# A change to a kernel

A Trainium2 kernel in Tile for eight cores. Each change is traced through the code before it is run; then its result is given, and at the end why.

## The inputs

From the reference program:

~~~python
D_MODEL = 1024
BATCH = 1
SEQ = 512
DEPTH = 1
N_META = 16
BLOCK_Q = 128
RMS_EPS = 1e-6
MLA_HEADS = 16
MLA_Q_RANK = 256
MLA_KV_RANK = 128
MLA_NOPE_DIM = 64
MLA_ROPE_DIM = 32
MLA_V_DIM = 64
MLA_WIDTH = MLA_HEADS * MLA_V_DIM
MLA_SCALE = 1.0 / math.sqrt(MLA_NOPE_DIM + MLA_ROPE_DIM)
ROPE_THETA = 10000.0
FOX_HEADS = 16
FOX_HEAD_DIM = 64
FOX_WIDTH = FOX_HEADS * FOX_HEAD_DIM
FOX_SCALE = 1.0 / math.sqrt(FOX_HEAD_DIM)
IN_SPLITS = (MLA_Q_RANK, MLA_KV_RANK, MLA_ROPE_DIM, MLA_WIDTH,
             FOX_WIDTH, FOX_WIDTH, FOX_WIDTH, FOX_HEADS, FOX_WIDTH,
             D_MODEL, D_MODEL)
IN_WIDTH = sum(IN_SPLITS)
kernel_name = 'hybrid_mla_fox_gated_merge'
_drawn_inputs = setup_float32
def setup_float32(seed: int = 0) -> dict:
    key = jax.random.key(0)
    ks = jax.random.split(key, 13)
    f32 = jnp.float32
    def gain(k, n):
        return 1.0 + 0.1 * jax.random.normal(k, (DEPTH, n), f32)
    def dense(k, fan_in, fan_out):
        return jax.random.normal(k, (DEPTH, fan_in, fan_out), f32) * fan_in ** -0.5
    return {
        'x': jax.random.normal(ks[0], (BATCH, SEQ, D_MODEL), f32),
        'meta_tokens': jax.random.normal(ks[1], (N_META, D_MODEL), f32),
        'pre_norm_g': gain(ks[2], D_MODEL),
        'w_in': dense(ks[3], D_MODEL, IN_WIDTH),
        'fox_forget_b': jax.random.uniform(ks[4], (DEPTH, FOX_HEADS), f32, 1.0, 4.0),
        'mla_q_norm_g': gain(ks[5], MLA_Q_RANK),
        'mla_kv_norm_g': gain(ks[6], MLA_KV_RANK),
        'w_uq': dense(ks[7], MLA_Q_RANK, MLA_HEADS * (MLA_NOPE_DIM + MLA_ROPE_DIM)),
        'w_ukv': dense(ks[8], MLA_KV_RANK, MLA_HEADS * (MLA_NOPE_DIM + MLA_V_DIM)),
        'w_br_mla': dense(ks[9], MLA_WIDTH, D_MODEL),
        'w_br_fox': dense(ks[10], FOX_WIDTH, D_MODEL),
        'w_out': dense(ks[11], D_MODEL, D_MODEL),
        'post_norm_g': gain(ks[12], D_MODEL),
    }
def setup_float32(seed=0):
    import zlib
    import numpy as np
    out = dict(_drawn_inputs(seed))
    spreads = {}
    factors = {}
    for name, (base, spread) in spreads.items():
        noise = np.random.default_rng([zlib.crc32(name.encode()), seed]).standard_normal(out[name].shape)
        drawn = base * np.exp(spread * noise) if base else spread * noise
        out[name] = __import__('jax').numpy.asarray(drawn.astype(out[name].dtype))
    for name, factor in factors.items():
        out[name] = (out[name] * factor).astype(out[name].dtype)
    return out
def setup_inputs():
    return {k: jnp.asarray(v).astype(jnp.bfloat16) for k, v in setup_float32(0).items()}
~~~

## The kernel

This version passes the check below.

~~~python
import math
import ml_dtypes
import numpy as np
from concourse import bass, bass_isa, mybir
BF = mybir.dt.bfloat16
F32 = mybir.dt.float32
ACT = mybir.ActivationFunctionType
ALU = mybir.AluOpType
AX = mybir.AxisListType
D = 1024
NM = 16
S = 512
L = S + NM
EPS = 1e-6
MLA_SCALE = 1.0 / math.sqrt(96.0)
FOX_SCALE = 0.125
O_LAT, O_ZM, O_FQ, O_FK, O_FV, O_F, O_ZF, O_G = 0, 416, 1440, 2464, 3488, 4512, 4528, 5552
G8 = [list(range(8))]
SHARD = ("core_a", "core_b", "hbm")
def input_shard_spec():
    return {
        "w_uq": (None, None, SHARD),
        "w_ukv": (None, None, SHARD),
        "fox_forget_b": (None, SHARD),
    }
ONES2 = float(np.array([1.0, 1.0], ml_dtypes.bfloat16).view(np.float32)[0])
def _rope_tables():
    half = 16
    inv = 10000.0 ** (-np.arange(half, dtype=np.float64) / half)
    ang = np.arange(L, dtype=np.float64)[:, None] * inv[None, :]
    c, s = np.cos(ang), np.sin(ang)
    ktab = np.concatenate([c, c, -s, s], axis=1).astype(np.float32)
    cq = np.concatenate([c.T, c.T], 0)[:, NM:]
    sq = np.concatenate([-s.T, s.T], 0)[:, NM:]
    qtab = np.concatenate([cq, sq], 0).astype(ml_dtypes.bfloat16)
    return ktab, qtab
def kernel(tc, ins, outs):
    nc = tc.nc
    PE, DVE, SC, GP, SP = nc.tensor, nc.vector, nc.scalar, nc.gpsimd, nc.sync
    out = outs[0]
    x, meta, w_in = ins["x"], ins["meta_tokens"], ins["w_in"]
    ktab_np, qtab_np = _rope_tables()
    ktab_d = nc.inline_tensor(ktab_np, name="ktab_c")
    qtab_d = nc.inline_tensor(qtab_np, name="qtab_c")
    with tc.block(schedule_with_timeline_sim=True):
        with (
            tc.sbuf_pool(name="sb", bufs=1) as sb,
            tc.sbuf_pool(name="wk", bufs=2) as wk,
            tc.psum_pool(name="ps", bufs=2) as ps,
        ):
            def T(shape, dt, name):
                return sb.tile(shape, dt, name=name)
            def pbf(name, tag):
                return ps.tile([128, 1024], BF, name=name, tag=tag, bufs=2)
            def pf(name, tag):
                return ps.tile([128, 512], F32, name=name, tag=tag, bufs=2)
            def behind(ins, other):
                tc.add_manual_dep(ins.ins, other.ins.name,
                                  mybir.DependencyInfo(mybir.DependencyClass.NoSync, mybir.DependencyReason.DATA),
                                  reason="issue order")
            def after(ins, other):
                tc.add_manual_dep(ins.ins, other.ins.name,
                                  mybir.DependencyInfo(mybir.DependencyClass.Sync, mybir.DependencyReason.DATA),
                                  reason="load pacing")
            gl = T([11, 128], BF, "gl")
            SC.dma_start(out=gl[0:8, :], in_=ins["pre_norm_g"][0, :].rearrange("(k p) -> k p", p=128))
            SC.dma_start(out=gl[8:10, :], in_=ins["mla_q_norm_g"][0, :].rearrange("(k p) -> k p", p=128))
            SC.dma_start(out=gl[10:11, :], in_=ins["mla_kv_norm_g"][:, :])
            xb = [T([128, D], BF, f"xb{b}") for b in range(4)]
            xo = T([80, D], BF, "xo")
            for b in range(4):
                SP.dma_start(out=xb[b][:], in_=x[0, 128 * b:128 * (b + 1), :])
            SP.dma_start(out=xo[64:80, :], in_=meta[:, :])
            pid = SP.partition_id()
            w_v = w_in[0].rearrange("(k p) n -> p k n", p=128)
            def wload(name, off, n):
                t = T([128, 8, n], BF, name)
                return t, SP.dma_start(out=t[:], in_=w_v[:, :, bass.ds(pid * n + off, n)])
            wfv = T([128, 8, 130], BF, "wfv")
            SP.dma_start(out=wfv[:, :, 0:128], in_=w_v[:, :, bass.ds(pid * 128 + O_FV, 128)])
            SP.dma_start(out=wfv[:, :, 128:130], in_=w_v[:, :, bass.ds(pid * 2 + O_F, 2)])
            fb = T([128, 2], BF, "fb")
            SP.dma_start(out=fb[:], in_=ins["fox_forget_b"][0:1, :].broadcast_to([128, 2]))
            SP.dma_start(out=xo[0:64, :], in_=x[0, bass.ds(pid * 64, 64), :])
            wlat = T([128, 8, 416], BF, "wlat")
            for h in range(2):
                SP.dma_start(out=wlat[:, 4 * h:4 * h + 4, :], in_=w_v[:, 4 * h:4 * h + 4, 0:416])
            ktab = T([80, 64], F32, "ktab")
            SP.dma_start(out=ktab[64:80, :], in_=ktab_d[0:NM, :])
            SP.dma_start(out=ktab[0:64, :], in_=ktab_d[bass.ds(pid * 64 + NM, 64), :])
            wfk, _ = wload("wfk", O_FK, 128)
            wfq, _ = wload("wfq", O_FQ, 128)
            wz = T([128, 8, 256], BF, "wz")
            SP.dma_start(out=wz[:, :, 128:256], in_=w_v[:, :, bass.ds(pid * 128 + O_ZF, 128)])
            SP.dma_start(out=wz[:, :, 0:128], in_=w_v[:, :, bass.ds(pid * 128 + O_ZM, 128)])
            wuq_r = T([128, 2, 192], BF, "wuq_r")
            SP.dma_start(out=wuq_r[:], in_=ins["w_uq"][0].rearrange("(k p) n -> p k n", p=128))
            wukv = T([128, 2, 128], BF, "wukv")
            for w in range(2):
                SP.dma_start(out=wukv[:, w, :].rearrange("p (h c) -> p h c", h=2),
                             in_=ins["w_ukv"][0].rearrange("p (h w c) -> p h w c", h=2, w=2)[:, :, w, :])
            qtab = T([128, 2, S], BF, "qtab")
            for h in range(2):
                SP.dma_start(out=qtab[64 - 64 * h:128 - 64 * h, h, :], in_=qtab_d[:, :])
            wg, _ = wload("wg", O_G, 256)
            held = []
            wbr = {}
            for nm in ("w_br_fox", "w_br_mla", "w_out"):
                wbr[nm] = T([128, 8, D], BF, nm)
                v = ins[nm][0].rearrange("(k p) n -> p k n", p=128)
                for h in range(8):
                    held.append(SP.dma_start(out=wbr[nm][:, h, :], in_=v[:, h, :]))
            wout = wbr["w_out"]
            gbc = T([128, 256], BF, "gbc")
            xr = T([128, 2, 256], BF, "xr")
            for j in range(4):
                held.append(SP.dma_start(out=gbc[32 * j:32 * j + 32, :],
                            in_=ins["post_norm_g"][0:1, 256 * j:256 * j + 256].broadcast_to([32, 256])))
                held.append(SP.dma_start(out=xr[32 * j:32 * j + 32, :, :],
                                         in_=x[0, bass.ds(pid * 64, 64), 256 * j:256 * j + 256]
                                         .rearrange("(c t) f -> t c f", c=2)))
            for i in range(4, len(held)):
                after(held[i], held[i - 4])
            SC.preload_act_table_set("natural_log_exp_and_others")
            ident = T([128, 128], BF, "ident")
            DVE.memset(ident[:], 1.0)
            GP.affine_select(out=ident[:], in_=ident[:], pattern=[[1, 128]], compare_op=ALU.is_equal, fill=0.0,
                             base=0, channel_multiplier=-1)
            W = T([128, 384], F32, "W")
            DVE.memset(W[:], 1.0)
            GP.affine_select(out=W[:], in_=W[:], pattern=[[1, 384]], compare_op=ALU.is_equal, fill=0.0,
                             base=-128, channel_multiplier=-1)
            identf = W[:, 128:256]
            warm = T([128, 512], BF, "warm")
            DVE.memset(warm[:].bitcast(F32), ONES2)
            wp = pf("warm", "o")
            for _ in range(7):
                PE.matmul(wp[:], lhsT=warm[:, 0:128], rhs=warm[:], start=True, stop=True)
            tri = T([128, L], BF, "tri")
            DVE.memset(tri[:].bitcast(F32), ONES2)
            GP.affine_select(out=tri[:], in_=tri[:], pattern=[[1, L]], compare_op=ALU.is_ge, fill=0.0,
                             base=0, channel_multiplier=-1)
            quad = T([128, 4, 32], F32, "quad")
            DVE.tensor_reduce(out=quad[:, 0, :], in_=W[:, 128:256].rearrange("p (q j) -> p j q", q=4), axis=AX.X, op=ALU.add)
            DVE.tensor_copy(out=quad[:, 1:4, :], in_=quad[:, 0:1, :].to_broadcast([128, 3, 32]))
            epst = T([128, 1], F32, "epst")
            DVE.memset(epst[:], EPS)
            KF = [T([128, L], BF, f"KF{h}") for h in range(2)]
            QF = [T([128, S], BF, f"QF{h}") for h in range(2)]
            KM = [T([128, L], BF, f"KM{h}") for h in range(2)]
            QM = [T([128, S], BF, f"QM{h}") for h in range(2)]
            VF = T([128, 5, 2, 65], BF, "VF")
            VM = T([128, 5, 2, 65], BF, "VM")
            LF = T([128, 5, 65], BF, "LF")
            PT = {(br, h): T([128, 6 * S], BF, f"P{br}{h}") for br in "fm" for h in range(2)}
            P = {k: t[:, 0:5 * S].rearrange("p (k c) -> p k c", k=5) for k, t in PT.items()}
            own0 = [(0, 64), (64, 128)]
            aug = [(64, 128), (0, 64)]
            for h in range(2):
                a, b = aug[h]
                DVE.memset(KF[h][a:b, :].bitcast(F32), ONES2)
                DVE.memset(QF[h][a:b, :], 0.0)
            DVE.memset(VF[:, :, :, 64:65], 2.0)
            GP.memset(qtab[0:64, 0, :], 1.0)
            GP.memset(qtab[64:128, 1, :], 1.0)
            DVE.memset(VM[:, :, :, 64:65], 2.0)
            DVE.memset(LF[:], 0.0)
            ss = T([128, 4], F32, "ss")
            sso = T([80, 1], F32, "sso")
            sqa = T([128, D], BF, "sqa")
            sqd = T([128, D], BF, "sqd")
            def square(b, src, n, eng, dst):
                if eng == "A":
                    return SC.activation(out=sqa[0:n, :], in_=src[0:n, :], func=ACT.Square, accum_out=dst)
                return DVE.scalar_tensor_tensor(out=sqd[0:n, :], in0=src[0:n, :], scalar=1.0, in1=src[0:n, :],
                                                op0=ALU.mult, op1=ALU.mult, accum_out=dst)
            square(0, xb[0], 128, "A", ss[:, 0:1])
            square(2, xb[2], 128, "A", ss[:, 2:3])
            gT = T([128, 11], F32, "gT")
            gp = pbf("gp", "mm")
            PE.transpose(gp[:, 0:11], gl[:], ident[0:11, 0:11])
            gcp = DVE.tensor_copy(out=gT[:], in_=gp[:, 0:11])
            def power(name, src, n, c):
                t = T([128, c], F32, name + "l")
                SC.activation(out=t[0:n, :], in_=src, func=ACT.Ln)
                r = T([128, c], F32, name)
                last = SC.activation(out=r[0:n, :], in_=t[0:n, :], func=ACT.Exp, scale=-0.5)
                return r, last
            uT = T([128, 8, L], BF, "uT")
            uo = T([128, 8, 80], BF, "uo")
            firstD = lastD = None
            for pr in range(2):
                for hf in range(2):
                    tp = pbf(f"tp{pr}{hf}", "w" if pr == 0 else "s")
                    for kk in range(4):
                        k = 4 * hf + kk
                        for b in range(2):
                            PE.transpose(tp[:, 256 * kk + 128 * b:256 * kk + 128 * b + 128],
                                         xb[2 * pr + b][:, 128 * k:128 * k + 128], ident[:])
                    c0 = NM + 256 * pr
                    for kk in range(4):
                        k = 4 * hf + kk
                        if hf == 0:
                            lastD = DVE.tensor_scalar(out=uT[:, k, c0:c0 + 256], in0=tp[:, 256 * kk:256 * kk + 256],
                                              scalar1=gT[:, k:k + 1], scalar2=None, op0=ALU.mult)
                            if pr == 0:
                                firstD = lastD
                        else:
                            lastA = SC.activation(out=uT[:, k, c0:c0 + 256], in_=tp[:, 256 * kk:256 * kk + 256], func=ACT.Copy,
                                          scale=gT[:, k:k + 1])
            tp = pbf("tpo", "mm")
            for k in range(8):
                PE.transpose(tp[:, 80 * k:80 * k + 80], xo[0:80, 128 * k:128 * k + 128], ident[0:80, 0:80])
            DVE.tensor_tensor(out=uo[:], in0=tp[:, 0:640].rearrange("p (k t) -> p k t", k=8),
                              in1=gT[:, 0:8].unsqueeze(2).to_broadcast([128, 8, 80]), op=ALU.mult)
            GP.tensor_copy(out=uT[:, :, 0:NM], in_=uo[:, :, 64:80])
            behind(square(1, xb[1], 128, "D", ss[:, 1:2]), firstD)
            behind(square(3, xb[3], 128, "D", ss[:, 3:4]), lastD)
            behind(square(4, xo, 80, "A", sso[:]), lastA)
            mcol = T([128, 4], F32, "mcol")
            DVE.tensor_scalar(out=mcol[:], in0=ss[:], scalar1=1.0 / D, scalar2=EPS, op0=ALU.mult, op1=ALU.add)
            r6 = T([128, 6], F32, "r6")
            DVE.memset(r6[:], 0.0)
            lcol = T([128, 4], F32, "lcol")
            SC.activation(out=lcol[:], in_=mcol[:], func=ACT.Ln)
            SC.activation(out=r6[:, 1:5], in_=lcol[:], func=ACT.Exp, scale=-0.5)
            rcol = r6[:, 1:5]
            mown = T([80, 1], F32, "mown")
            DVE.tensor_scalar(out=mown[:], in0=sso[:], scalar1=1.0 / D, scalar2=EPS, op0=ALU.mult, op1=ALU.add)
            rown, _ = power("rown", mown[:], 80, 1)
            mo = T([80, 2], F32, "mo")
            meps = T([80, 1], F32, "meps")
            DVE.tensor_scalar(out=meps[:], in0=mown[:], scalar1=EPS, scalar2=None, op0=ALU.mult)
            R = T([128, L], F32, "R")
            rps0 = pf("rps0", "s")
            rps1 = pf("rps1", "s")
            PE.matmul(rps1[:, 0:NM], lhsT=rown[0:80, 0:1].to_broadcast([80, 128]), rhs=W[0:80, 192:208], start=True,
                      stop=True)
            PE.matmul(rps1[:, 64:69], lhsT=W[:, 112:240], rhs=r6[:, 1:6], start=True, stop=False)
            PE.matmul(rps1[:, 64:69], lhsT=W[:, 240:368], rhs=r6[:, 0:5], start=False, stop=False)
            rlast = PE.matmul(rps1[:, 64:65], lhsT=W[0:80, 192:320], rhs=rown[0:80, 0:1], start=False, stop=True)
            rp = T([128, 5], F32, "rp")
            DVE.tensor_copy(out=rp[:], in_=rps1[:, 64:69])
            DVE.tensor_copy(out=R[:, 0:NM], in_=rps1[:, 0:NM])
            rhalf = T([128, 4], F32, "rhalf")
            DVE.tensor_scalar(out=rhalf[:], in0=rcol[:], scalar1=0.5, scalar2=None, op0=ALU.mult)
            fl = T([128, 5, 2], F32, "fl")
            DVE.memset(fl[:, 4, :], 0.0)
            late = []
            for g in range(2):
                vps = pf(f"vps{g}", "mm")
                kts = (1, 2, 3) if g == 0 else (4, 0)
                for j, kt in enumerate(kts):
                    n = 128 if kt < 4 else 16
                    for k in range(8):
                        PE.matmul(vps[0:n, 130 * j:130 * j + 130], lhsT=uT[:, k, 128 * kt:128 * kt + n], rhs=wfv[:, k, :],
                                  start=k == 0, stop=k == 7)
                for j, kt in enumerate(kts):
                    n = 128 if kt < 4 else 16
                    DVE.scalar_tensor_tensor(out=fl[0:n, kt, :], in0=vps[0:n, 130 * j + 128:130 * j + 130],
                                             scalar=rp[0:n, kt:kt + 1], in1=fb[0:n, :], op0=ALU.mult, op1=ALU.add)
                for j, kt in enumerate(kts):
                    n = 128 if kt < 4 else 16
                    vv = vps[0:n, 130 * j:130 * j + 128].rearrange("p (h c) -> p h c", h=2)
                    vf = SC.activation(out=VF[0:n, kt, :, 0:64], in_=vv, func=ACT.Copy, scale=rp[0:n, kt:kt + 1])
                    if g == 1:
                        late.append(vf)
            flf = fl[:].rearrange("p a b -> p (a b)")
            ab = T([128, 10], F32, "ab")
            SC.activation(out=ab[:], in_=flf, func=ACT.Abs)
            SC.activation(out=ab[:], in_=ab[:], func=ACT.Exp, scale=-1.0)
            lfa = SC.activation(out=ab[:], in_=ab[:], func=ACT.Ln, bias=1.0)
            lf = T([128, 10], F32, "lf")
            DVE.scalar_tensor_tensor(out=lf[:], in0=flf, scalar=0.0, in1=ab[:], op0=ALU.min, op1=ALU.subtract)
            lfv = lf[:].rearrange("p (a b) -> p a b", b=2)
            lh = T([128, 5, 4], BF, "lh")
            DVE.tensor_copy(out=lh[:, :, 0:2], in_=lfv)
            lfl = DVE.tensor_tensor(out=lh[:, :, 2:4], in0=lfv, in1=lh[:, :, 0:2], op=ALU.subtract)
            DVE.tensor_copy(out=LF[:, :, 64:65], in_=lfv[:, :, 0:1])
            DVE.tensor_copy(out=LF[:, :, 0:1], in_=lfv[:, :, 1:2])
            lat = pf("lat", "o")
            for k in range(8):
                PE.matmul(lat[0:80, 0:416], lhsT=uo[:, k, :], rhs=wlat[:, k, :], start=k == 0, stop=k == 7)
            ln = T([80, 512], BF, "ln")
            lsq = wk.tile([128, 256], BF, name="lsq", tag="lsq", bufs=1)
            sq_ = T([80, 2], F32, "lss")
            SC.activation(out=lsq[0:80, :], in_=lat[0:80, 0:256], func=ACT.Square, accum_out=sq_[:, 0:1])
            SC.activation(out=lsq[0:80, 0:128], in_=lat[0:80, 256:384], func=ACT.Square, accum_out=sq_[:, 1:2])
            for j, n in ((0, 256), (1, 128)):
                DVE.scalar_tensor_tensor(out=mo[:, j:j + 1], in0=sq_[:, j:j + 1], scalar=1.0 / n, in1=meps[:],
                                         op0=ALU.mult, op1=ALU.add)
            ro, lro = power("ro", mo[:], 80, 2)
            kt1 = T([80, 32], F32, "kt1")
            kt2 = T([80, 32], F32, "kt2")
            DVE.scalar_tensor_tensor(out=kt1[:], in0=lat[0:80, 384:416], scalar=rown[0:80, :], in1=ktab[:, 0:32], op0=ALU.mult,
                                     op1=ALU.mult)
            DVE.scalar_tensor_tensor(out=kt2[:, 0:16], in0=lat[0:80, 400:416], scalar=rown[0:80, :], in1=ktab[:, 32:48], op0=ALU.mult,
                                     op1=ALU.mult)
            DVE.scalar_tensor_tensor(out=kt2[:, 16:32], in0=lat[0:80, 384:400], scalar=rown[0:80, :], in1=ktab[:, 48:64], op0=ALU.mult,
                                     op1=ALU.mult)
            DVE.tensor_tensor(out=ln[:, 384:512].rearrange("p (r c) -> p r c", r=4),
                              in0=kt1[:].unsqueeze(1).to_broadcast([80, 4, 32]),
                              in1=kt2[:].unsqueeze(1).to_broadcast([80, 4, 32]), op=ALU.add)
            DVE.tensor_scalar(out=ln[:, 0:256], in0=lat[0:80, 0:256], scalar1=ro[0:80, 0:1], scalar2=None, op0=ALU.mult)
            DVE.tensor_scalar(out=ln[:, 256:384], in0=lat[0:80, 256:384], scalar1=ro[0:80, 1:2], scalar2=None, op0=ALU.mult)
            kps = pf("kps", "w")
            kpm = pf("kpm", "o")
            for k in range(8):
                km = PE.matmul(kps[:], lhsT=wfk[:, k, :], rhs=uT[:, k, NM:L], start=k == 0, stop=k == 7)
                behind(km, rlast)
            for k in range(8):
                PE.matmul(kpm[:, 0:NM], lhsT=wfk[:, k, :], rhs=uT[:, k, 0:NM], start=k == 0, stop=k == 7)
            for b in range(4):
                PE.matmul(rps0[:, 128 * b:128 * b + 128], lhsT=r6[:, b + 1:b + 2].to_broadcast([128, 128]), rhs=identf,
                          start=True, stop=True)
            behind(SC.copy(out=R[:, NM:L], in_=rps0[:]), lfa)
            for vf in late:
                behind(vf, lfa)
            for h in range(2):
                a, b = own0[h]
                ke = DVE.tensor_tensor(out=KF[h][a:b, NM:L], in0=kps[a:b, :], in1=R[a:b, NM:L], op=ALU.mult)
                behind(ke, lfl)
                ke = DVE.tensor_tensor(out=KF[h][a:b, 0:NM], in0=kpm[a:b, 0:NM], in1=R[a:b, 0:NM], op=ALU.mult)
                behind(ke, lfl)
            cps = pf("cps", "o")
            ones = tri[:, 400:528]
            for kt in range(5):
                n = 128 if kt < 4 else 16
                for t in range(kt + 1):
                    m = 128 if t < 4 else 16
                    mk = tri[0:m, 0:n] if t == kt else ones[0:m, 0:n]
                    PE.matmul(cps[0:n, 4 * kt:4 * kt + 4], lhsT=mk, rhs=lh[0:m, t, :], start=t == 0, stop=t == kt)
            ncum = T([128, 5, 2], F32, "ncum")
            ctmp = T([128, 5, 2], F32, "ctmp")
            for (p0, p1, a, b) in ((0, 128, 0, 4), (0, 16, 4, 5)):
                cv = cps[p0:p1, 4 * a:4 * b].rearrange("p (k c) -> p k c", c=4)
                DVE.tensor_copy(out=ctmp[p0:p1, a:b, :], in_=cv[:, :, 0:2])
                DVE.scalar_tensor_tensor(out=ncum[p0:p1, a:b, :], in0=cv[:, :, 2:4], scalar=-1.0, in1=ctmp[p0:p1, a:b, :],
                                         op0=ALU.mult, op1=ALU.subtract)
            rps = pf("rps", "mm")
            for kt in range(5):
                n = 128 if kt < 4 else 16
                qs = max(0, 128 * kt - NM)
                toff = NM if kt == 0 else 0
                PE.matmul(rps[0:65, qs:S], lhsT=LF[0:n, kt, :], rhs=tri[0:n, toff:toff + S - qs], start=kt == 0,
                          stop=kt == 4)
            qps = pf("qps", "w")
            for k in range(8):
                PE.matmul(qps[:], lhsT=wfq[:, k, :], rhs=uT[:, k, NM:L], start=k == 0, stop=k == 7)
            tpl = pbf("tpl", "o")
            for c in range(4):
                PE.transpose(tpl[:, 80 * c:80 * c + 80], ln[:, 128 * c:128 * c + 128], ident[0:80, 0:80])
            lat_tx = T([128, 4, 64], BF, "lat_tx")
            lat_m = T([128, 4, NM], BF, "lat_m")
            tv = tpl[:, 0:320].rearrange("p (c t) -> p c t", c=4)
            DVE.tensor_tensor(out=lat_tx[:, 0:3, :], in0=tv[:, 0:3, 0:64],
                              in1=gT[:, 8:11].unsqueeze(2).to_broadcast([128, 3, 64]), op=ALU.mult)
            DVE.tensor_copy(out=lat_tx[:, 3, :], in_=tv[:, 3, 0:64])
            DVE.tensor_tensor(out=lat_m[:, 0:3, :], in0=tv[:, 0:3, 64:80],
                              in1=gT[:, 8:11].unsqueeze(2).to_broadcast([128, 3, NM]), op=ALU.mult)
            DVE.tensor_copy(out=lat_m[:, 3, :], in_=tv[:, 3, 64:80])
            lat_rx = T([128, 8, 256], BF, "lat_rx")
            with tc.collective(replica_groups=G8, shared_outs=[lat_rx[:]], sems=1, stream="lat") as cc:
                (rs_,) = cc.sems
                inc = cc.remote_dma_broadcast_einops(lat_rx[:], lat_tx[:].rearrange("p c t -> p (c t)"), remote_sem=rs_,
                                                     repeat="R p f -> S p R f")
                cc.wait_inc(rs_, inc, acquire=[lat_rx[:]])
            lrx = lat_rx[:].rearrange("p r (c t) -> p r c t", c=4)
            for h in range(2):
                a, b = own0[h]
                DVE.tensor_tensor(out=QF[h][a:b, :], in0=qps[a:b, :], in1=R[a:b, NM:L], op=ALU.mult)
            SC.activation(out=QF[0][64:65, :], in_=rps[64:65, :], func=ACT.Copy, scale=1.0 / FOX_SCALE)
            qrow = SC.activation(out=QF[1][0:1, :], in_=rps[0:1, :], func=ACT.Copy, scale=1.0 / FOX_SCALE)
            pre = SC.preload_act_table_set("exp_and_others")
            behind(pre, qrow)
            behind(pre, lro)
            szt = T([128, 4, 256], F32, "szt")
            rsum = T([128, 4, 4], F32, "rsum")
            og = {br: T([128, 4, 128], BF, "og" + br) for br in "fm"}
            otx = T([128, 2, S], BF, "otx")
            orx = T([128, 16, 64], BF, "orx")
            def scores(br, h, Q, K, scale):
                p = P[(br, h)]
                GP.memset(PT[(br, h)][:, S:S + 4 * 640].rearrange("p (k c) -> p k c", c=640)[:, :, 0:112], 0.0)
                for kt in range(5):
                    n = 128 if kt < 4 else 16
                    qs = max(0, 128 * kt - NM)
                    sp = pf(f"s{br}{h}{kt}", "s")
                    last_s[0] = PE.matmul(sp[0:n, 0:S - qs], lhsT=K[:, 128 * kt:128 * kt + n], rhs=Q[:, qs:S], start=True,
                                          stop=True)
                    bias = ncum[0:n, kt, h:h + 1] if br == "f" else 0.0
                    SC.activation(out=p[0:n, kt, qs:S], in_=sp[0:n, 0:S - qs], func=ACT.Exp, scale=scale, bias=bias)
                    w = 112 if kt == 0 else n
                    GP.affine_select(out=p[0:n, kt, qs:qs + w], in_=p[0:n, kt, qs:qs + w], pattern=[[1, w]],
                                     compare_op=ALU.is_ge, fill=0.0, base=NM if kt == 0 else 0, channel_multiplier=-1)
            vcount = []
            last_s = [None]
            def values(br, h, V, zoff, idx, tag="o"):
                p = P[(br, h)]
                op = pf(f"o{br}{h}{len(vcount)}", tag)
                vcount.append(0)
                for qb in range(4):
                    for kt in range(qb + 2):
                        n = 128 if kt < 4 else 16
                        PE.matmul(op[:, 65 * qb:65 * qb + 65], lhsT=p[0:n, kt, 128 * qb:128 * qb + 128],
                                  rhs=V[0:n, kt, h, :], start=kt == 0, stop=kt == qb + 1)
                ov = op[:, 0:260].rearrange("p (q c) -> p q c", c=65)
                DVE.reciprocal(out=rsum[:, idx, :], in_=ov[:, :, 64])
                for qb in range(4):
                    DVE.scalar_tensor_tensor(out=og[br][:, qb, 64 * h:64 * h + 64], in0=ov[:, qb, 0:64],
                                             scalar=rsum[:, idx, qb:qb + 1], in1=szt[:, qb, zoff + 64 * h:zoff + 64 * h + 64],
                                             op0=ALU.mult, op1=ALU.mult)
            onesc = T([128, 1], F32, "onesc")
            DVE.memset(onesc[:], 1.0)
            lot = [None]
            ltp = [None]
            flag = T([1, 1], mybir.dt.int32, "flag")
            SF = T([128, S], F32, "SF")
            SM = T([128, S], F32, "SM")
            ST = T([128, 5, S], F32, "ST")
            def turn(tag, brs):
                for i, br in enumerate(brs):
                    tp = pbf("tpg" + br + tag, tag)
                    for qb in range(4):
                        ltp[0] = PE.transpose(tp[:, 128 * qb:128 * qb + 128], og[br][:, qb, :], ident[:])
                    lot[0] = DVE.tensor_copy(out=otx[:, "fm".index(br), :], in_=tp[:, 0:512])
            def guard():
                sv = rsum[:].rearrange("p a b -> p (a b)")
                cl = T([128, 16], F32, "cl")
                ok = T([128, 16], F32, "ok")
                cnt = T([128, 1], F32, "cnt")
                DVE.tensor_scalar(out=cl[:], in0=sv, scalar1=1e-30, scalar2=1e20, op0=ALU.max, op1=ALU.min)
                DVE.scalar_tensor_tensor(out=ok[:], in0=cl[:], scalar=1.0, in1=sv, op0=ALU.mult, op1=ALU.is_equal,
                                         accum_out=cnt[:])
                fp = pf("flg", "mm")
                PE.matmul(fp[0:1, 0:1], lhsT=cnt[:], rhs=onesc[:], start=True, stop=True)
                DVE.tensor_copy(out=flag[:], in_=fp[0:1, 0:1])
                turn("mm", "m")
            def again(last_gate):
                fv = nc.values_load(flag[0:1, 0:1], min_val=0, max_val=2048,
                                    engines=[mybir.EngineType.PE, mybir.EngineType.DVE, mybir.EngineType.Activation,
                                             mybir.EngineType.Pool])
                with tc.If(fv != 2048):
                    for br, h in (("f", 0), ("f", 1), ("m", 0), ("m", 1)):
                        Q, K, V, scale, zoff, i0 = ((QF, KF, VF, FOX_SCALE, 128, 0) if br == "f" else
                                                    (QM, KM, VM, MLA_SCALE, 0, 2))
                        for kt in range(5):
                            n = 128 if kt < 4 else 16
                            qs = max(0, 128 * kt - NM)
                            sp = pf(f"t{br}{h}{kt}", "s")
                            behind(PE.matmul(sp[0:n, 0:S - qs], lhsT=K[h][:, 128 * kt:128 * kt + n], rhs=Q[h][:, qs:S],
                                             start=True, stop=True), last_gate)
                            bias = ncum[0:n, kt, h:h + 1] if br == "f" else 0.0
                            DVE.memset(ST[:, kt, :], -1e30)
                            if br == "f":
                                DVE.tensor_scalar(out=ST[0:n, kt, qs:S], in0=sp[0:n, 0:S - qs], scalar1=scale, scalar2=bias,
                                                  op0=ALU.mult, op1=ALU.add)
                            else:
                                DVE.tensor_scalar(out=ST[0:n, kt, qs:S], in0=sp[0:n, 0:S - qs], scalar1=scale, scalar2=None,
                                                  op0=ALU.mult)
                            w = 112 if kt == 0 else n
                            GP.affine_select(out=ST[0:n, kt, qs:qs + w], in_=ST[0:n, kt, qs:qs + w], pattern=[[1, w]],
                                             compare_op=ALU.is_ge, fill=-1e30, base=NM if kt == 0 else 0,
                                             channel_multiplier=-1)
                        DVE.tensor_tensor(out=SM[:], in0=ST[:, 0, :], in1=ST[:, 1, :], op=ALU.max)
                        for kt in (2, 3, 4):
                            DVE.tensor_tensor(out=SM[:], in0=SM[:], in1=ST[:, kt, :], op=ALU.max)
                        GP.partition_all_reduce(SF[:], SM[:], 128, bass_isa.ReduceOp.max)
                        for kt in range(5):
                            n = 128 if kt < 4 else 16
                            qs = max(0, 128 * kt - NM)
                            DVE.tensor_tensor(out=ST[0:n, kt, qs:S], in0=ST[0:n, kt, qs:S], in1=SF[0:n, qs:S],
                                              op=ALU.subtract)
                            SC.activation(out=P[(br, h)][0:n, kt, qs:S], in_=ST[0:n, kt, qs:S], func=ACT.Exp)
                        values(br, h, V, zoff, i0 + h, "s")
                    turn("s", "fm")
            def ship():
                after(held[20], lot[0])
                with tc.collective(replica_groups=G8, shared_outs=[orx[:]], sems=1, stream="o") as cc:
                    (rs_,) = cc.sems
                    inc = cc.remote_dma_broadcast_einops(orx[:].rearrange("p (r b) t -> p r b t", r=8),
                                                         otx[:].rearrange("p b (s t) -> p b s t", s=8),
                                                         remote_sem=rs_, rearrange="R p b S t -> S p R b t")
                    cc.wait_inc(rs_, inc, acquire=[orx[:]])
            scores("f", 0, QF[0], KF[0], FOX_SCALE)
            wuq = T([128, 2, 2, 128], BF, "wuq")
            for dst, src, h in (((0, 64), 0, 0), ((64, 96), 64, 0), ((96, 112), 80, 0), ((112, 128), 64, 0),
                                ((0, 32), 160, 1), ((32, 48), 176, 1), ((48, 64), 160, 1), ((64, 128), 96, 1)):
                n = dst[1] - dst[0]
                GP.tensor_copy(out=wuq[:, :, h, dst[0]:dst[1]], in_=wuq_r[:, :, src:src + n])
            ckv = T([128, L], BF, "ckv")
            GP.tensor_copy(out=ckv[:, 0:NM], in_=lat_m[:, 2, :])
            DVE.tensor_copy(out=ckv[:, NM:L].rearrange("p (r t) -> p r t", r=8), in_=lrx[:, :, 2, :])
            for h in range(2):
                a, b = aug[h]
                GP.tensor_copy(out=KM[h][a:b, 0:NM], in_=lat_m[a:b, 3, :])
                GP.tensor_copy(out=KM[h][a:b, NM:L].rearrange("p (r t) -> p r t", r=8), in_=lrx[a:b, :, 3, :])
            def qup(h):
                qp = pf(f"qp{h}", "mm")
                for c in range(2):
                    PE.matmul(qp[:], lhsT=wuq[:, c, h, :], rhs=lrx[:, :, c, :], start=c == 0, stop=c == 1)
                DVE.tensor_tensor(out=QM[h][:], in0=qp[:], in1=qtab[:, h, :], op=ALU.mult)
            qup(0)
            knp = pf("knp", "o")
            wk_n = wukv[:, 0, :]
            PE.matmul(knp[:], lhsT=wk_n, rhs=ckv[:, NM:L], start=True, stop=True)
            knm = pf("knm", "mm")
            PE.matmul(knm[:, 0:NM], lhsT=wk_n, rhs=ckv[:, 0:NM], start=True, stop=True)
            for h in range(2):
                a, b = own0[h]
                if h == 1:
                    SC.copy(out=KM[h][a:b, NM:L], in_=knp[a:b, :])
                else:
                    DVE.tensor_copy(out=KM[h][a:b, NM:L], in_=knp[a:b, :])
                DVE.tensor_copy(out=KM[h][a:b, 0:NM], in_=knm[a:b, 0:NM])
            qup(1)
            vmp = pf("vmp", "mm")
            vmt = pf("vmt", "mm")
            for kt in range(5):
                n = 128 if kt < 4 else 16
                dst = vmp[:, 128 * kt:128 * kt + 128] if kt < 4 else vmt[0:n, 0:128]
                PE.matmul(dst, lhsT=ckv[:, 128 * kt:128 * kt + n], rhs=wukv[:, 1, :], start=True, stop=True)
            DVE.tensor_copy(out=VM[:, 0:4, :, 0:64], in_=vmp[:].rearrange("p (k h c) -> p k h c", k=4, h=2))
            DVE.tensor_copy(out=VM[0:16, 4, :, 0:64], in_=vmt[0:16, 0:128].rearrange("p (h c) -> p h c", h=2))
            scores("f", 1, QF[1], KF[1], FOX_SCALE)
            scores("m", 0, QM[0], KM[0], MLA_SCALE)
            scores("m", 1, QM[1], KM[1], MLA_SCALE)
            for g in range(2):
                zp = pf(f"zp{g}", "w")
                for j in range(2):
                    qb = 2 * g + j
                    for k in range(8):
                        PE.matmul(zp[:, 256 * j:256 * j + 256], lhsT=uT[:, k, NM + 128 * qb:NM + 128 * qb + 128],
                                  rhs=wz[:, k, :], start=k == 0, stop=k == 7)
                th = wk.tile([128, 512], F32, name=f"th{g}", tag="th", bufs=2)
                for j in range(2):
                    SC.activation(out=th[:, 256 * j:256 * j + 256], in_=zp[:, 256 * j:256 * j + 256], func=ACT.Tanh,
                                  scale=rhalf[:, 2 * g + j:2 * g + j + 1])
                DVE.scalar_tensor_tensor(out=szt[:, 2 * g:2 * g + 2, :].rearrange("p a b -> p (a b)"), in0=th[:], scalar=1.0,
                                         in1=zp[:], op0=ALU.add, op1=ALU.mult)
                GP.tensor_tensor(out=szt[:, 2 * g:2 * g + 2, :], in0=szt[:, 2 * g:2 * g + 2, :],
                                 in1=rcol[:, 2 * g:2 * g + 2].unsqueeze(2).to_broadcast([128, 2, 256]), op=ALU.mult)
            values("f", 0, VF, 128, 0)
            values("f", 1, VF, 128, 1)
            turn("mm", "f")
            values("m", 0, VM, 0, 2)
            values("m", 1, VM, 0, 3)
            guard()
            gtx = T([128, 2, S], BF, "gtx")
            grx = T([128, 16, 64], BF, "grx")
            gps = [pf(f"gps{j}", "w") for j in range(2)]
            for j in range(2):
                for k in range(8):
                    gm = PE.matmul(gps[j][:], lhsT=wg[:, k, 128 * j:128 * j + 128], rhs=uT[:, k, NM:L], start=k == 0,
                                   stop=k == 7)
                    behind(gm, last_s[0] if j == 0 and k < 6 else ltp[0])
            again(gm)
            for j in range(2):
                th = wk.tile([128, 512], F32, name=f"tg{j}", tag="th", bufs=2)
                behind(DVE.tensor_tensor(out=th[:], in0=gps[j][:], in1=R[:, NM:L], op=ALU.mult), lot[0])
                last_tanh = SC.activation(out=gtx[:, j, :], in_=th[:], func=ACT.Tanh, scale=0.5)
            ship()
            with tc.collective(replica_groups=G8, shared_outs=[grx[:]], sems=1, stream="g") as cc:
                (rs_,) = cc.sems
                inc = cc.remote_dma_broadcast_einops(grx[:].rearrange("p (r j) t -> p r j t", r=8),
                                                     gtx[:].rearrange("p j (s t) -> p j s t", s=8), remote_sem=rs_,
                                                     rearrange="R p j S t -> S p R j t")
                cc.wait_inc(rs_, inc, acquire=[grx[:]])
            pre = SC.preload_act_table_set("natural_log_exp_and_others")
            behind(pre, last_tanh)
            def ybranch(br, w, hf):
                yp = pf(f"y{br}{hf}", "s" if br == "f" else "o")
                for c in range(4):
                    ct = 4 * hf + c
                    for k in range(8):
                        PE.matmul(yp[:, 64 * c:64 * c + 64], lhsT=w[:, k, 128 * ct:128 * ct + 128],
                                  rhs=orx[:, 2 * k + "fm".index(br), :], start=k == 0, stop=k == 7)
                return yp[:, 0:256].rearrange("p (c t) -> p c t", c=4)
            uf = T([128, 8, 64], F32, "uf")
            um = T([128, 8, 64], F32, "um")
            mT = T([128, 8, 64], BF, "mT")
            for hf in range(2):
                yv = ybranch("f", wbr["w_br_fox"], hf)
                a, b = 4 * hf, 4 * hf + 4
                DVE.scalar_tensor_tensor(out=uf[:, a:b, :], in0=grx[:, 8 + a:8 + b, :], scalar=1.0, in1=yv, op0=ALU.add,
                                         op1=ALU.mult)
            for hf in range(2):
                yv = ybranch("m", wbr["w_br_mla"], hf)
                a, b = 4 * hf, 4 * hf + 4
                DVE.scalar_tensor_tensor(out=um[:, a:b, :], in0=grx[:, a:b, :], scalar=1.0, in1=yv, op0=ALU.add,
                                         op1=ALU.mult)
                DVE.tensor_tensor(out=mT[:, a:b, :], in0=uf[:, a:b, :], in1=um[:, a:b, :], op=ALU.add)
            mg = [T([128, 256], F32, f"mg{c}") for c in range(2)]
            ftx = [T([128, 256], BF, f"ftx{c}") for c in range(2)]
            frx = [T([128, 8, 256], BF, f"frx{c}") for c in range(2)]
            for c in range(2):
                xp = pf(f"xp{c}", "w")
                for k in range(8):
                    for j in range(4):
                        PE.matmul(xp[32 * j:32 * j + 32, 0:256], lhsT=mT[:, k, 32 * c:32 * c + 32],
                                  rhs=wout[:, k, 256 * j:256 * j + 256], start=k == 0, stop=k == 7,
                                  tile_position=(0, 32 * j))
                sqx = T([128, 256], BF, f"sqx{c}")
                fss = T([128, 1], F32, f"fss{c}")
                SC.activation(out=sqx[:], in_=xp[:, 0:256], func=ACT.Square, scale=0.5, accum_out=fss[:])
                DVE.scalar_tensor_tensor(out=mg[c][:], in0=xp[:, 0:256], scalar=0.5, in1=gbc[:], op0=ALU.mult,
                                         op1=ALU.mult)
                fsp = pf(f"fsp{c}", "mm")
                PE.matmul(fsp[:, 0:1], lhsT=quad[:].rearrange("p a b -> p (a b)"), rhs=fss[:], start=True, stop=True)
                rl = T([128, 1], F32, f"rl{c}")
                SC.activation(out=rl[:], in_=fsp[:, 0:1], func=ACT.Ln, scale=1.0 / D, bias=epst[:])
                rr = T([128, 1], F32, f"rr{c}")
                SC.activation(out=rr[:], in_=rl[:], func=ACT.Exp, scale=-0.5)
                DVE.scalar_tensor_tensor(out=ftx[c][:], in0=mg[c][:], scalar=rr[:], in1=xr[:, c, :], op0=ALU.mult,
                                         op1=ALU.add)
                ov = out[0].rearrange("(r c t) (j f) -> c j t r f", c=2, t=32, j=4)
                for e in range(2):
                    a, b = 64 * e, 64 * e + 64
                    with tc.collective(replica_groups=G8, shared_outs=[frx[c][a:b]], sems=1, stream=f"fin{c}{e}") as cc:
                        (rs_,) = cc.sems
                        inc = cc.remote_dma_broadcast_einops(frx[c][a:b], ftx[c][a:b], remote_sem=rs_,
                                                             repeat="R p f -> S p R f")
                        cc.wait_inc(rs_, inc, acquire=[frx[c][a:b]])
                    for j in (2 * e, 2 * e + 1):
                        (SP if j % 2 == 0 else SC).dma_start(out=ov[c, j], in_=frx[c][32 * j:32 * j + 32, :, :])
~~~

## The check

Each version is built for the chip and then run in the instruction-level simulator with its race detector on. The run must end, and the outputs must be finite and agree with the reference within bounds. A version can fail by a data race, a semaphore race, a deadlock, NaN or inf, wrong values, a read of memory that it has not written, or a refusal by the build. The simulator fills memory that was never written with NaN and refuses most reads of bytes that still belong to an earlier tile. Tile gives a tile its slot at its first write; tiles of one tag take their slots in the order in which the code first writes them, while other ready work may be reordered; a deadlock over slots is found when the kernel is built.

## Change 1, to the kernel above

~~~diff
--- before.py
+++ after.py
@@ -71,8 +71,10 @@
             for b in range(4):
                 SP.dma_start(out=xb[b][:], in_=x[0, 128 * b:128 * (b + 1), :])
             SP.dma_start(out=xo[64:80, :], in_=meta[:, :])
+            w_v = w_in[0].rearrange("(k p) n -> p k n", p=128)
+            wlat = T([128, 8, 416], BF, "wlat")
+            SP.dma_start(out=wlat[:, 0:4, :], in_=w_v[:, 0:4, 0:416])
             pid = SP.partition_id()
-            w_v = w_in[0].rearrange("(k p) n -> p k n", p=128)
             def wload(name, off, n):
                 t = T([128, 8, n], BF, name)
                 return t, SP.dma_start(out=t[:], in_=w_v[:, :, bass.ds(pid * n + off, n)])
@@ -82,9 +84,7 @@
             fb = T([128, 2], BF, "fb")
             SP.dma_start(out=fb[:], in_=ins["fox_forget_b"][0:1, :].broadcast_to([128, 2]))
             SP.dma_start(out=xo[0:64, :], in_=x[0, bass.ds(pid * 64, 64), :])
-            wlat = T([128, 8, 416], BF, "wlat")
-            for h in range(2):
-                SP.dma_start(out=wlat[:, 4 * h:4 * h + 4, :], in_=w_v[:, 4 * h:4 * h + 4, 0:416])
+            SP.dma_start(out=wlat[:, 4:8, :], in_=w_v[:, 4:8, 0:416])
             ktab = T([80, 64], F32, "ktab")
             SP.dma_start(out=ktab[64:80, :], in_=ktab_d[0:NM, :])
             SP.dma_start(out=ktab[0:64, :], in_=ktab_d[bass.ds(pid * 64 + NM, 64), :])
@@ -209,8 +209,10 @@
                             lastA = SC.activation(out=uT[:, k, c0:c0 + 256], in_=tp[:, 256 * kk:256 * kk + 256], func=ACT.Copy,
                                           scale=gT[:, k:k + 1])
             tp = pbf("tpo", "mm")
+            tpos = []
             for k in range(8):
-                PE.transpose(tp[:, 80 * k:80 * k + 80], xo[0:80, 128 * k:128 * k + 128], ident[0:80, 0:80])
+                tpo = PE.transpose(tp[:, 80 * k:80 * k + 80], xo[0:80, 128 * k:128 * k + 128], ident[0:80, 0:80])
+                tpos.append(tpo)
             DVE.tensor_tensor(out=uo[:], in0=tp[:, 0:640].rearrange("p (k t) -> p k t", k=8),
                               in1=gT[:, 0:8].unsqueeze(2).to_broadcast([128, 8, 80]), op=ALU.mult)
             GP.tensor_copy(out=uT[:, :, 0:NM], in_=uo[:, :, 64:80])
@@ -253,8 +255,11 @@
                 for j, kt in enumerate(kts):
                     n = 128 if kt < 4 else 16
                     for k in range(8):
-                        PE.matmul(vps[0:n, 130 * j:130 * j + 130], lhsT=uT[:, k, 128 * kt:128 * kt + n], rhs=wfv[:, k, :],
+                        vm_ = PE.matmul(vps[0:n, 130 * j:130 * j + 130], lhsT=uT[:, k, 128 * kt:128 * kt + n], rhs=wfv[:, k, :],
                                   start=k == 0, stop=k == 7)
+                if g == 0:
+                    for t in tpos:
+                        behind(t, vm_)
                 for j, kt in enumerate(kts):
                     n = 128 if kt < 4 else 16
                     DVE.scalar_tensor_tensor(out=fl[0:n, kt, :], in0=vps[0:n, 130 * j + 128:130 * j + 130],
@@ -322,6 +327,25 @@
                 behind(ke, lfl)
                 ke = DVE.tensor_tensor(out=KF[h][a:b, 0:NM], in0=kpm[a:b, 0:NM], in1=R[a:b, 0:NM], op=ALU.mult)
                 behind(ke, lfl)
+            tpl = pbf("tpl", "o")
+            for c in range(4):
+                PE.transpose(tpl[:, 80 * c:80 * c + 80], ln[:, 128 * c:128 * c + 128], ident[0:80, 0:80])
+            lat_tx = T([128, 4, 64], BF, "lat_tx")
+            lat_m = T([128, 4, NM], BF, "lat_m")
+            tv = tpl[:, 0:320].rearrange("p (c t) -> p c t", c=4)
+            DVE.tensor_tensor(out=lat_tx[:, 0:3, :], in0=tv[:, 0:3, 0:64],
+                              in1=gT[:, 8:11].unsqueeze(2).to_broadcast([128, 3, 64]), op=ALU.mult)
+            DVE.tensor_copy(out=lat_tx[:, 3, :], in_=tv[:, 3, 0:64])
+            DVE.tensor_tensor(out=lat_m[:, 0:3, :], in0=tv[:, 0:3, 64:80],
+                              in1=gT[:, 8:11].unsqueeze(2).to_broadcast([128, 3, NM]), op=ALU.mult)
+            DVE.tensor_copy(out=lat_m[:, 3, :], in_=tv[:, 3, 64:80])
+            lat_rx = T([128, 8, 256], BF, "lat_rx")
+            with tc.collective(replica_groups=G8, shared_outs=[lat_rx[:]], sems=1, stream="lat") as cc:
+                (rs_,) = cc.sems
+                inc = cc.remote_dma_broadcast_einops(lat_rx[:], lat_tx[:].rearrange("p c t -> p (c t)"), remote_sem=rs_,
+                                                     repeat="R p f -> S p R f")
+                cc.wait_inc(rs_, inc, acquire=[lat_rx[:]])
+            lrx = lat_rx[:].rearrange("p r (c t) -> p r c t", c=4)
             cps = pf("cps", "o")
             ones = tri[:, 400:528]
             for kt in range(5):
@@ -347,25 +371,6 @@
             qps = pf("qps", "w")
             for k in range(8):
                 PE.matmul(qps[:], lhsT=wfq[:, k, :], rhs=uT[:, k, NM:L], start=k == 0, stop=k == 7)
-            tpl = pbf("tpl", "o")
-            for c in range(4):
-                PE.transpose(tpl[:, 80 * c:80 * c + 80], ln[:, 128 * c:128 * c + 128], ident[0:80, 0:80])
-            lat_tx = T([128, 4, 64], BF, "lat_tx")
-            lat_m = T([128, 4, NM], BF, "lat_m")
-            tv = tpl[:, 0:320].rearrange("p (c t) -> p c t", c=4)
-            DVE.tensor_tensor(out=lat_tx[:, 0:3, :], in0=tv[:, 0:3, 0:64],
-                              in1=gT[:, 8:11].unsqueeze(2).to_broadcast([128, 3, 64]), op=ALU.mult)
-            DVE.tensor_copy(out=lat_tx[:, 3, :], in_=tv[:, 3, 0:64])
-            DVE.tensor_tensor(out=lat_m[:, 0:3, :], in0=tv[:, 0:3, 64:80],
-                              in1=gT[:, 8:11].unsqueeze(2).to_broadcast([128, 3, NM]), op=ALU.mult)
-            DVE.tensor_copy(out=lat_m[:, 3, :], in_=tv[:, 3, 64:80])
-            lat_rx = T([128, 8, 256], BF, "lat_rx")
-            with tc.collective(replica_groups=G8, shared_outs=[lat_rx[:]], sems=1, stream="lat") as cc:
-                (rs_,) = cc.sems
-                inc = cc.remote_dma_broadcast_einops(lat_rx[:], lat_tx[:].rearrange("p c t -> p (c t)"), remote_sem=rs_,
-                                                     repeat="R p f -> S p R f")
-                cc.wait_inc(rs_, inc, acquire=[lat_rx[:]])
-            lrx = lat_rx[:].rearrange("p r (c t) -> p r c t", c=4)
             for h in range(2):
                 a, b = own0[h]
                 DVE.tensor_tensor(out=QF[h][a:b, :], in0=qps[a:b, :], in1=R[a:b, NM:L], op=ALU.mult)
@@ -382,17 +387,25 @@
             def scores(br, h, Q, K, scale):
                 p = P[(br, h)]
                 GP.memset(PT[(br, h)][:, S:S + 4 * 640].rearrange("p (k c) -> p k c", c=640)[:, :, 0:112], 0.0)
-                for kt in range(5):
-                    n = 128 if kt < 4 else 16
-                    qs = max(0, 128 * kt - NM)
-                    sp = pf(f"s{br}{h}{kt}", "s")
-                    last_s[0] = PE.matmul(sp[0:n, 0:S - qs], lhsT=K[:, 128 * kt:128 * kt + n], rhs=Q[:, qs:S], start=True,
-                                          stop=True)
-                    bias = ncum[0:n, kt, h:h + 1] if br == "f" else 0.0
-                    SC.activation(out=p[0:n, kt, qs:S], in_=sp[0:n, 0:S - qs], func=ACT.Exp, scale=scale, bias=bias)
-                    w = 112 if kt == 0 else n
-                    GP.affine_select(out=p[0:n, kt, qs:qs + w], in_=p[0:n, kt, qs:qs + w], pattern=[[1, w]],
-                                     compare_op=ALU.is_ge, fill=0.0, base=NM if kt == 0 else 0, channel_multiplier=-1)
+                for kts in ((0,), (1,), (2, 3, 4)):
+                    sp = pf(f"s{br}{h}{kts[0]}", "s")
+                    c = 0
+                    cols = []
+                    for kt in kts:
+                        n = 128 if kt < 4 else 16
+                        qs = max(0, 128 * kt - NM)
+                        last_s[0] = PE.matmul(sp[0:n, c:c + S - qs], lhsT=K[:, 128 * kt:128 * kt + n], rhs=Q[:, qs:S],
+                                              start=True, stop=True)
+                        cols.append(c)
+                        c += S - qs
+                    for kt, c in zip(kts, cols):
+                        n = 128 if kt < 4 else 16
+                        qs = max(0, 128 * kt - NM)
+                        bias = ncum[0:n, kt, h:h + 1] if br == "f" else 0.0
+                        SC.activation(out=p[0:n, kt, qs:S], in_=sp[0:n, c:c + S - qs], func=ACT.Exp, scale=scale, bias=bias)
+                        w = 112 if kt == 0 else n
+                        GP.affine_select(out=p[0:n, kt, qs:qs + w], in_=p[0:n, kt, qs:qs + w], pattern=[[1, w]],
+                                         compare_op=ALU.is_ge, fill=0.0, base=NM if kt == 0 else 0, channel_multiplier=-1)
             vcount = []
             last_s = [None]
             def values(br, h, V, zoff, idx, tag="o"):
@@ -505,7 +518,7 @@
             wk_n = wukv[:, 0, :]
             PE.matmul(knp[:], lhsT=wk_n, rhs=ckv[:, NM:L], start=True, stop=True)
             knm = pf("knm", "mm")
-            PE.matmul(knm[:, 0:NM], lhsT=wk_n, rhs=ckv[:, 0:NM], start=True, stop=True)
+            kn = PE.matmul(knm[:, 0:NM], lhsT=wk_n, rhs=ckv[:, 0:NM], start=True, stop=True)
             for h in range(2):
                 a, b = own0[h]
                 if h == 1:
@@ -530,8 +543,10 @@
                 for j in range(2):
                     qb = 2 * g + j
                     for k in range(8):
-                        PE.matmul(zp[:, 256 * j:256 * j + 256], lhsT=uT[:, k, NM + 128 * qb:NM + 128 * qb + 128],
-                                  rhs=wz[:, k, :], start=k == 0, stop=k == 7)
+                        zm = PE.matmul(zp[:, 256 * j:256 * j + 256], lhsT=uT[:, k, NM + 128 * qb:NM + 128 * qb + 128],
+                                       rhs=wz[:, k, :], start=k == 0, stop=k == 7)
+                        if g == 1:
+                            behind(zm, kn)
                 th = wk.tile([128, 512], F32, name=f"th{g}", tag="th", bufs=2)
                 for j in range(2):
                     SC.activation(out=th[:, 256 * j:256 * j + 256], in_=zp[:, 256 * j:256 * j + 256], func=ACT.Tanh,
~~~

### Trace

1. The hunks in diff order.
 - a. `wlat` is allocated earlier. Its first half load moves before `pid`, its second half stays at the old place, and `w_v` moves up.
 - b. The eight `tpo` transposes (PSUM tag "mm") are collected in `tpos`.
 - c. In the `vps` loop, `vm_` names the matmul. At `g == 0` every item of `tpos` gets `behind(t, vm_)`.
 - d. The `tpl` transposes (tag "o"), `lat_tx`, `lat_m` and the "lat" collective move before `cps` (tag "o"); the old copy goes.
 - e. `scores` groups key tiles as (0), (1), (2,3,4), with one PSUM tile per group on tag "s".
 - f. `kn` names the `knm` matmul, and the `zp1` matmuls get `behind(zm, kn)` (tag "w").

2. Hunk a. The first load fills `wlat[:, 0:4, :]`, the second `wlat[:, 4:8, :]`. Together they are the eight k rows that `lat` reads as `wlat[:, k, :]`. The offset 0:416 needs no `pid`, and `w_v` is defined before both uses. The DMAs stay on SP and the sizes do not change. The bytes have the same writer as before.

3. Hunk e, bounds. The values of `qs` for kt 0..4 are 0, 112, 240, 368, 496, so the widths are 512, 400, 272, 144, 16. Group (2,3,4) uses columns 0..271, 272..415 and 416..431. The total of 432 fp32 is 1728 bytes, inside a 2 KiB bank. For kt = 4, n = 16: the matmul writes `sp[0:16, 416:432]` and Exp reads exactly those bytes. For kt = 2 it reads `sp[0:128, 0:272]`, for kt = 3 `sp[0:128, 272:416]`. Nothing unwritten is read.

4. Hunk e, accumulation bits. Can the second `start=True` in the bank spoil the first? The Trainium skill's PSUM page says that such a matmul clears written bits over the whole bank for its quadrants, but leaves the data. Each of the three products is one matmul with `start=True, stop=True`, and none adds later, so the cleared bits are never consulted. The Exp reads follow all three matmuls in the code, and Tile orders same-bank pairs on two engines. The `p[...]` destinations and the affine_select are unchanged, and `last_s[0]` still ends on kt = 4.

5. Hunk d. The "o" order becomes warm, lat, kpm, tpl, cps, rps being on "mm". With two slots, tpl can take lat's slot once the readers of lat finish: the two Squares, the kt1/kt2 ops and the two `ln` scalings. All of these precede tpl's transposes by data, since the transposes read `ln`. cps can then take kpm's slot after the two `KF[h][a:b, 0:NM]` products. Those are behind `lfl`, which needs `lf`, `ab`, `fl` and the `vps` tiles; none of them needs cps. `gT[:, 8:11]` was written by `gcp`. `lrx` is defined before its uses in `ckv`, `KM` and `qup`. The collective moves with its own `cc.wait_inc(rs_, inc, acquire=[lat_rx[:]])`, and its semaphore is not shared. No cycle appears in this part.

6. Hunk f. `kn` is traced before the `zp` loop. Its inputs are `wukv` and `ckv`, and `ckv` needs the "lat" collective. Does `knm`, or anything that it waits for, need zp1? `knm` is on "mm", after qp0. The "mm" tiles before it are gp, tpo, vps0, vps1, rps, qp0; none reads `szt`, which zp1 feeds. On "w" the order kps, qps, zp0, zp1, gps is kept. The edge goes from a later instruction to an earlier one and is harmless.

7. Hunks b and c, data first. `vps0` uses kt 1, 2, 3, that is `uT` columns 128..511. The tpo result reaches `uo` and then `uT[:, :, 0:NM]`, columns 0..15, which only kt = 0 reads, in `vps1`. So by data alone vps0's matmuls do not need tpo, and holding the transposes after them makes no data cycle. `vm_` at g = 0 is the k = 7, j = 2 matmul into `vps0[0:128, 260:390]`.

8. Hunks b and c, slots. `pbf("tpo", "mm")` and `pf("vps0", "mm")` share tag "mm" with bufs=2. In the code the first writes on this tag come as gp (`PE.transpose(gp[:, 0:11], ...)`), tpo (the k = 0 transpose), vps0 (j = 0, k = 0), vps1. gp holds one slot, tpo is to take the other, and vps0 gets gp's slot after `gcp`.
 A tile takes its slot at its first write, and tiles of one tag are first written in the code's order. So vps0's first matmul cannot go until tpo's first write has gone.

9. Can the new edge live with that order? `behind(ins, other)` puts `ins` after `other`, as `behind(km, rlast)` shows: km is held behind the earlier rlast. Here `ins` is each tpo transpose and `other` is `vm_`. `for t in tpos:` covers all eight, k = 0 included, so the first write to tpo is held until vps0's twenty-fourth matmul.
 That matmul follows vps0's first by accumulation and PE order, and the first follows tpo's first write by tag order. The loop reads: tpo k = 0 → needs `vm_` → needs vps0's first write → needs tpo's first write.

10. Could the free slots break it? A free slot does not help: even with gp released and two slots free, vps0 may not be first written ahead of tpo on the same tag. The older forward edge `behind(vf, lfa)` holds ScalarE writes to `VF`, a tile with one slot of its own and no tag-mate, so no order of first writes meets it there. Here both ends of the edge lie on tag "mm", and in the reverse order. The suspicion stands.

11. Weighing. Hunks a, d, e and f close on their lines. The edge from all of `tpos` to `vm_` contradicts the first-write order of tag "mm" on every schedule, independently of inputs, and would be met at scheduling, before any value is computed. The remaining doubt is whether the order within a tag binds when an edge opposes it; as stated, it does. The forecast is a deadlock over slots, found when the kernel is built.

Verdict before the run: it deadlocks (chance of passing: 14 in 100).

### Result

The version deadlocked.

~~~text
concourse.bass_interp.DeadlockException: Deadlock detected!
Tile zp0_649 (needed by I-650, InstMatmult from kernel.py::546) is waiting for a slot of tag 'w' of pool 'ps' (bufs=2); all of that tag's slots are held by kps_434, qps_506.
If the tiles on a line above must be live at the same time, raise bufs= for their tag or give some of them another tag.
Core 0, ins I-172, InstDMACopy from kernel.py::112 deadlocked waiting for instruction I-1118, InstTensorCopy from kernel.py::439 to complete in instruction I-172
Core 0, ins I-178, InstDMACopy from kernel.py::117 deadlocked waiting for instruction I-172, InstDMACopy from kernel.py::112 to complete in instruction I-178
Core 0, ins I-182, InstDMACopy from kernel.py::117 deadlocked waiting for instruction I-178, InstDMACopy from kernel.py::117 to complete in instruction I-182
Core 0, ins I-300, InstMatmult from kernel.py::214 deadlocked waiting for instruction I-367, InstMatmult from kernel.py::258 to start in instruction I-300
Core 0, ins I-301, InstMatmult from kernel.py::214 deadlocked waiting for instruction I-367, InstMatmult from kernel.py::258 to start in instruction I-301
Core 0, ins I-301, InstMatmult from kernel.py::214 deadlocked waiting for instruction I-300, InstMatmult from kernel.py::214 to start in instruction I-301
Core 0, ins I-302, InstMatmult from kernel.py::214 deadlocked waiting for instruction I-300, InstMatmult from kernel.py::214 to start in instruction I-302
Core 0, ins I-303, InstMatmult from kernel.py::214 deadlocked waiting for instruction I-300, InstMatmult from concourse/kerne
~~~

## Trying a fix

Step 9 found it: I-300, a line 214 transpose, waits for I-367 (line 258), the held-behind `vm_`. The `zp0_649` line likely follows from this; the message is cut. A repair must separate tpo's and vps0's tags; "o" fits, since lat and kpm need tpo by data anyway.

~~~diff
--- before.py
+++ after.py
@@ -209,5 +209,5 @@
                             lastA = SC.activation(out=uT[:, k, c0:c0 + 256], in_=tp[:, 256 * kk:256 * kk + 256], func=ACT.Copy,
                                           scale=gT[:, k:k + 1])
-            tp = pbf("tpo", "mm")
+            tp = pbf("tpo", "o")
             tpos = []
             for k in range(8):
~~~

On "mm" vps0 now follows gp directly, so `vm_` no longer needs tpo. On "o" the order is warm, tpo, lat, kpm, tpl, cps. lat reads `uo` and kpm reads `uT[:, :, 0:NM]`, so both follow tpo anyway. The tag keeps its two bank-sized slots, and PSUM its total. The remaining risk is a second cycle around the moved collective or the zp1 edge that the first one hid; none shows in the printed order. Chance of passing: 88 in 100.

The patched version passed the check.

The run confirms that the ring is gone and shows no second fault; the patched version was not run on a chip. The printed lines of the deadlock show the edge from `tpo` to `vm_`, but not the wait of `vps0` for `tpo`; that half rests on the stated order within a tag and on the patch, which changes only `tpo`'s tag. The patch cures the fault and gives up no part of the change: the edge to `vm_` stays, and lat and kpm need `uo` anyway. "A repair must separate tpo's and vps0's tags" is too strong: tracing tpo's transposes after `vps0`'s matmuls would also put the first writes in the order of the edge. No hunk was run alone.

## Why change 1 failed

The deciding rule, given with the check, is that tiles of one tag are first written in the order of the code, whatever slots are free. An edge that makes the earlier tile's first write wait for a matmul into the later tile can therefore never be met while both carry that tag. Before the change both tiles already carried "mm" in this order, and no edge opposed it.

On a chip. The build stops while the instructions are being ordered, so no program exists and nothing reaches a chip.

The trace in hindsight. The forecast was right. Step 9 decided it, with step 8's order gp, tpo, vps0, vps1 and the loop over all eight transposes. Step 6's conclusion holds: its list of "mm" tiles is right, nothing that fills one of them reads `szt`, and the patched version keeps the edge to `kn`. It is too broad about the inputs: `kn` reads only `ckv[:, 0:NM]`, which is copied from `lat_m`, so by data it does not need the collective. Step 7 is false in "which only kt = 0 reads, in `vps1`": the `kpm` matmuls also read `uT[:, k, 0:NM]`. `vps0` does not read those columns, so the step's conclusion stands.
Recounted and correct: widths 512, 400, 272, 144, 16, 432 columns, 1728 bytes, twenty-four matmuls. The result settles step 11's doubt whether tag order binds against an opposing edge. The moved "lat" block and the grouped scores pass as parts of the patched version.

To carry over. When a manual order edge makes the first write of an earlier-written tile wait for a write into a later-written one, check whether both share a tag: code order of first writes on that tag then closes a ring with the edge.
